# A change to a kernel

A Trainium2 kernel in raw Bass. Each change is traced through the code before it is run; then its result is given, and at the end why.

## The inputs

From the reference program:

~~~python
D_MODEL = 1024
BATCH = 1
SEQ = 128
DEPTH = 2
DEC_BATCH = 1
DEC_SEQ = 512
PAST_LEN = 128
GRID_W = 64
HEAD_DIM = 64
MIX_WIDTH = D_MODEL
GROUP_WIDTH = MIX_WIDTH // 4
N_HEADS_A = GROUP_WIDTH // HEAD_DIM
KV_HEADS_A = 2
Q_PER_KV = N_HEADS_A // KV_HEADS_A
N_HEADS_C = GROUP_WIDTH // HEAD_DIM
N_FOURIER_GROUPS = GROUP_WIDTH // HEAD_DIM
FOURIER_GROUP_DIM = HEAD_DIM
SHORT_CONV = 3
DELTA_CHUNK = 64
Q_BLOCK = 128
ROPE_THETA = 10000.0
D_FF = 2816
N_MOD = 9
EPS = 1e-6
SPLIT_SIZES = (N_HEADS_A * HEAD_DIM, KV_HEADS_A * HEAD_DIM, KV_HEADS_A * HEAD_DIM,
               GROUP_WIDTH, GROUP_WIDTH, GROUP_WIDTH,
               GROUP_WIDTH, GROUP_WIDTH, GROUP_WIDTH, GROUP_WIDTH,
               N_HEADS_C, N_HEADS_C, N_HEADS_C, N_HEADS_C,
               GROUP_WIDTH)
PROJ_WIDTH = sum(SPLIT_SIZES)
kernel_name = 'hybrid_diffusion_parallel_groups_step'
~~~

The reference program's inputs, by name, type and shape:

~~~text
x_prompt: float32 [1, 128, 1024]
x_sample: float32 [1, 512, 1024]
c: float32 [1, 1024]
cache_k: float32 [1, 2, 2, 128, 64]
cache_v: float32 [1, 2, 2, 128, 64]
state_delta: float32 [1, 2, 2, 4, 64, 64]
c_ctx: float32 [1024]
mod_w: float32 [2, 1024, 9216]
mod_b: float32 [2, 9216]
norm_ffn1: float32 [2, 1024]
norm_mix: float32 [2, 1024]
norm_ffn2: float32 [2, 1024]
ffn1_w1: float32 [2, 1024, 2816]
ffn1_w3: float32 [2, 1024, 2816]
ffn1_w2: float32 [2, 2816, 1024]
ffn2_w1: float32 [2, 1024, 2816]
ffn2_w3: float32 [2, 1024, 2816]
ffn2_w2: float32 [2, 2816, 1024]
w_in: float32 [2, 1024, 2576]
w_out: float32 [2, 1024, 1024]
q_norm: float32 [2, 64]
k_norm: float32 [2, 64]
conv_b_w: float32 [2, 3, 256]
conv_c_w: float32 [2, 3, 768]
delta_a_log: float32 [2, 2, 4]
delta_dt_bias: float32 [2, 2, 4]
delta_norm: float32 [2, 64]
final_norm: float32 [1024]
~~~

## The kernel

This version passes the check below. Parts that the changes do not touch are left out, as marked.

~~~python
from contextlib import ExitStack
import concourse.bass as bass
from concourse import mybir
F32 = mybir.dt.float32
F32R = mybir.dt.float32r
ALU = mybir.AluOpType
ACT = mybir.ActivationFunctionType
AX = mybir.AxisListType
P = 128
D = 1024
KC = D // P
DEPTH = 2
CTX, LAT = 128, 512
T = CTX + LAT
NT = T // P
# ... lines 16 to 26 left out
STREAMS = ((0, 0, CTX), (1, CTX, T))
HALVES = ((0, 320), (320, 640))
V_MODB, V_NORM, V_CONVB, V_CONVC, V_QN, V_KN, V_DN = 0, MODC, MODC + 24, MODC + 30, MODC + 48, MODC + 49, MODC + 50
V_ROWS = MODC + 51
C_QA, C_KA, C_VA, C_GB, C_GC, C_XB, C_QC, C_KC, C_VC, C_ZC, C_XD = 0, 2, 3, 4, 6, 8, 10, 12, 14, 16, 18
# ... lines 32 to 39 stand in the diff
T_ROT = T_BC + 7 * 128
T_SC = T_ROT + 128
T_SEL = T_SC + 2
T_ALL = T_SEL + 2
# ... lines 44 to 54 left out
    def __init__(self, sem, per_layer, credit=0):
        self.sem, self.per_layer, self.credit = sem, per_layer, credit
    def at(self, layer, n):
        return layer * self.per_layer + (n + self.credit)
def build(nc, a, tables, mixer_tables, outs):
    with ExitStack() as ctx:
# ... lines 61 to 63 left out
        def at(name, cols, dt=F32, offset=None):
            off = place[0] if offset is None else offset
            t = nc.alloc_sbuf_tensor_at(name, [P, cols], dt, offset=off)
            if offset is None:
                place[0] = off + (cols * 4 + 31) // 32 * 32
            made[name] = off
            return t
        xT = at("xT", KC * T)[:].rearrange("p (c t) -> p c t", c=KC)
        hh = at("hh", KC * T, F32R)[:].rearrange("p (c t) -> p c t", c=KC)
        hl = at("hl", KC * T, F32R)[:].rearrange("p (c t) -> p c t", c=KC)
# ... lines 74 to 76 left out
        PTt = at("PT", 21 * T)
        PT = PTt[:].rearrange("p (c t) -> p c t", c=21)
        pt0 = made["PT"]
        gh = at("gh", 4 * T, F32R, pt0)[:].rearrange("p (g t) -> p g t", g=4)
        gl = at("gl", 4 * T, F32R, pt0 + 4 * T * 4)[:].rearrange("p (g t) -> p g t", g=4)
        PS = PT[:, 20, :]
        tb = at("tb", T_ALL)[:]
# ... lines 84 to 99 left out
        sq7 = ar("sq7", A0, 7 * T + 0)[:, 0:7 * T].rearrange("p (c t) -> p c t", c=7) if A0 + 7 * T <= 12288 else None
        cv = ar("cv", A0 + 7 * T, 2 * T).rearrange("p (b t) -> p b t", b=2)
        rrow = cv
        xcs = ar("xcs", A0, 5 * 256).rearrange("p (t n) -> p t n", t=5)
        kall = ar("kall", A0 + 1280, T)
        vtok = ar("vtok", A0 + 1920, 6 * 128).rearrange("p (t n) -> p t n", t=6)
        pexp = ar("pexp", A0 + 2688, 2 * T).rearrange("p (b t) -> p b t", b=2)
        pTs = ar("pTs", A0 + 3968, T).rearrange("p (k n) -> p k n", k=5)
# ... lines 108 to 111 left out
        def dn(name, off, d, cols):
            return ar(f"{name}{d}", d * 6144 + off, cols)
        dd = []
# ... lines 115 to 122 stand in the diff
        oC = PT[:, 0:2, :]
        ktok = PT[:, 4:6, :].rearrange("p c (t n) -> p c t n", t=NT)
# ... lines 125 to 133 left out
        mraw = [PTt[:, 12 * T + 2048 * m:12 * T + 2048 * (m + 1)].rearrange("p (k n) -> p k n", k=KC) for m in range(2)]
        mrow = PTt[:, 12 * T + 4096:12 * T + 4608].rearrange("p (m n) -> p m n", m=2)
        sil = PT[:, 8:10, :]
        gf = PT[:, 10:12, :]
        gk = lambda i: gsm[:, 40 * i:40 * i + 40].rearrange("p (t e) -> p t e", t=NT)
        G_BETA, G_G, G_GC, G_EG, G_BG, G_KD, G_EGL, G_T = range(8)
# ... lines 140 to 146 stand in the diff
            return ps_all[:, b * 512 + at:b * 512 + at + n]
        def pair(q):
            return ps_all[:, q * 1024 + 192:q * 1024 + 832]
        def tiles5(b):
# ... lines 151 to 156 stand in the diff
            return Event(S(name), per_layer, credit)
        raw_full = [S(f"raw_full{s}") for s in range(3)]
# ... lines 159 to 186 left out
        sp_x = ev("sp_x", 1)
        gt_done, gt_used, gc_done, gc_ready, gexp_ready, gcol_ready = (ev(n, 1) for n in ("gt_done", "gt_used", "gc_done", "gc_ready", "gexp_ready", "gcol_ready"))
# ... lines 189 to 195 stand in the diff
        oc_ready, oc_gate, oc_hi, oc_lo = ev("oc_ready", 1), ev("oc_gate", 1), ev("oc_hi", 1), ev("oc_lo", 1, 1)
        kv_out = ev("kv_out", 32)
# ... lines 198 to 207 left out
        def settle(eng):
            eng.sem_inc(settled, 1)
# ... lines 210 to 216 left out
        def _(sp):
            sp.dma_start(tb, tables).then_inc(tables_in, 16)
# ... lines 219 to 244 left out
            with sp.Fori(0, DEPTH) as l:
# ... lines 246 to 249 left out
                settle(sp)
# ... lines 251 to 287 left out
        def _(pool):
            pool.memset(vrow, 0.0)
            pool.drain().then_inc(vec_zero, 1)
# ... lines 291 to 295 left out
            pool.drain().then_inc(vec_zero, 1)
            def sums(l, st):
                for c in range(1, KC - 1):
# ... lines 299 to 305 stand in the diff
                def vec(row, n, src):
                    pool.dma_start(vrow[row:row + n, :], src).then_inc(vec_in, 16)
# ... lines 308 to 310 left out
                for n, name in enumerate(("norm_ffn1", "norm_mix", "norm_ffn2")):
                    vec(V_NORM + 8 * n, 8, a[name][one].rearrange("o (k p) -> (o k) p", p=P))
                vec(V_CONVB, 6, a["conv_b_w"][one].rearrange("o j (k p) -> (o j k) p", p=P))
                vec(V_CONVC, 18, a["conv_c_w"][one].rearrange("o j (k p) -> (o j k) p", p=P))
# ... lines 315 to 320 stand in the diff
                pool.dma_start(ub, mixer_tables).then_inc(mt_in.sem, 16)
                for g, name in enumerate(("delta_a_log", "delta_dt_bias")):
                    pool.dma_start(adt[32:40, g:g + 1], a[name][one].rearrange("o d (h u) -> (o d h) u", u=1)).then_inc(mt_in.sem, 16)
                pool.wait_ge(bc_used.sem, bc_used.at(l, 7))
                settle(pool)
# ... lines 326 to 330 left out
                settle(pool)
# ... lines 332 to 338 left out
                settle(pool)
                pool.memset(PT[:, 2:4, 0:512], 0.0)
                pool.memset(oC, 0.0)
                pool.drain().then_inc(oz_ready.sem, 1)
                pool.wait_ge(oz_ready.sem, oz_ready.at(l, 1))
                settle(pool)
                for c in range(2):
                    for g in range(2):
# ... lines 347 to 363 stand in the diff
                    pool.wait_ge(dv[d]["ose"].sem, dv[d]["ose"].at(l, 1))
                settle(pool)
# ... lines 366 to 368 left out
                                       Sctx[64 * g:64 * g + 64, :, c, 64 * g:64 * g + 64]).then_inc(st_out.sem, 16)
                with pool.Fori(1, NT) as i:
# ... lines 371 to 377 stand in the diff
                return pe.matmul(out, lhsT, rhs, start=start, stop=stop, skip_group_check=loose)
            def chunk_product(q, u, ks, first_k=None, start=True, stop=True, rhs=None, wait_k=None):
# ... lines 380 to 382 left out
                for i, (wk, mk) in enumerate(ks):
# ... lines 384 to 386 left out
                    for p_, (wt, mv) in enumerate(((wh, mh), (wh, ml), (wl, mh))):
# ... lines 388 to 409 left out
            def modulation_cols(l, n):
                pe.wait_ge(mrow_ready.sem, mrow_ready.at(l, n + 1))
                pe.wait_ge(mcol_used.sem, mcol_used.at(l, n))
                for m in range(2):
                    for c in range(2):
                        mm = fp32(mod_cols[:, 4 * m + 2 * c:4 * m + 2 * c + 2], mrow[:, m, c * P:(c + 1) * P], tcol(T_SEL, 2))
# ... lines 416 to 481 left out
            pe.transpose(bank(4, 128), vrow, ident).then_inc(cond_done, 1)
# ... lines 483 to 487 left out
            with pe.Fori(0, DEPTH) as l:
                pe.wait_ge(vec_in, 16 * 12 * (l + 1))
                pe.wait_ge(acc_used.sem, acc_used.at(l, 0))
                pe.transpose(bank(6, 128), vrow, ident).then_inc(vecT_done.sem, 1)
# ... lines 492 to 544 left out
                pe.transpose(bank(1, 128, 256), ckr, ident).then_inc(tr_done.sem, 1)
                for n, c in enumerate((C_QA, C_QA + 1, C_KA)):
                    fp32(bank(2 + n), tcol(T_ROT), PT[:, c, CTX:T]).then_inc(rot_done.sem, 1)
# ... lines 548 to 607 left out
                settle(pe)
                for t in range(NT):
                    pe.transpose(bank(0, 8, 8 * t), PS[0:8, t * P:(t + 1) * P], ident[0:8, 0:8])
                for t in range(NT):
                    mm = pe.transpose(bank(2, 8, 8 * t), PS[32:40, t * P:(t + 1) * P], ident[32:40, 32:40])
                mm.then_inc(gt_done.sem, 1)
                for k, (chunk) in enumerate((C_KC, C_KC + 1, C_VC, C_VC + 1)):
                    if k >= 2:
                        pe.wait_ge(kv_used.sem, kv_used.at(l, k - 1))
                    for t in range(NT):
                        mm = pe.transpose(tiles5((4, 6)[k % 2])[:, t, :], PT[:, chunk, t * P:(t + 1) * P], ident)
# ... lines 619 to 624 left out
                for t in range(NT):
                    mm = pe.transpose(tiles5(2)[0:8, t, :], gk(G_GC)[:, t, :], ident)
# ... lines 627 to 632 left out
                settle(pe)
                def delta(tiles, n, St):
                    cols = [bass.ds(t * P, P) for t in tiles]
                    h4 = lambda d, b: bank(4 * d + b).rearrange("p (h t) -> p h t", h=4)
                    h2 = lambda d, b: bank(4 * d + b, 256).rearrange("p (c t) -> p c t", c=2)
                    for d in range(2):
                        e = dv[d]
                        if not (isinstance(n, int) and n == 0):
                            pe.wait_ge(e["ose"].sem, e["ose"].at(l, n))
                            settle(pe)
                        for h in range(4):
                            r = 4 * d + h
                            fp32(h4(d, 0)[:, h, :], ident[0:8, r:r + 1].to_broadcast([8, P]), gcr[:, cols[d]])
                        for c in range(2):
                            sel = tb[0:8, T_BC + 128 * (2 * d + c):T_BC + 128 * (2 * d + c) + 128]
                            fp32(bank(4 * d + 1, 128, 128 * c), sel, er[:, cols[d]])
                            mm = fp32(bank(4 * d + 1, 128, 256 + 128 * c), sel, PS[0:8, cols[d]])
                        mm.then_inc(e["bcast"].sem, 1)
                    for d in range(2):
                        b, e = dd[d], dv[d]
                        pe.wait_ge(e["staged"].sem, e["staged"].at(l, n + 1))
                        for h in range(4):
                            g, c = 64 * (h % 2), h // 2
                            fp32(bank(4 * d + 2 + h % 2, P, c * P), b["kst"][g:g + 64, c, :], b["qst"][g:g + 64, c, :])
                            mm = fp32(bank(4 * d + 2 + h % 2, P, 256 + c * P), b["kst"][g:g + 64, c, :], b["kbT"][g:g + 64, c, :])
# ... lines 658 to 695 stand in the diff
                        pe.wait_ge(e["wte"].sem, e["wte"].at(l, n + 1))
# ... lines 697 to 703 stand in the diff
                        b, e = dd[d], dv[d]
                        pe.wait_ge(e["vne"].sem, e["vne"].at(l, n + 1))
                        for c in range(2):
                            fp32(h2(d, 2)[:, c, :], St[:, d, c, :], b["qg"][:, c, :])
                            for g in range(2):
                                fp32(h2(d, 2)[64 * g:64 * g + 64, c, :], b["vnew"][:, c, 64 * g:64 * g + 64], b["AQ"][:, 2 * c + g, :],
                                     False, True, loose=True)
                        for c in range(2):
                            mm = fp32(h2(d, 3)[:, c, :], b["kdec"][:, c, :], b["vnew"][:, c, :])
# ... lines 713 to 716 left out
                for d in range(2):
                    pe.wait_ge(dv[d]["ose"].sem, dv[d]["ose"].at(l, NT))
# ... lines 719 to 731 left out
            for t in range(NT):
                for q in range(2):
# ... lines 734 to 737 left out
                    for c in range(4):
                        mm = pe.transpose(bank(n % 4, 128, c * 128), xT[:, 4 * q + c, t * P:(t + 1) * P], ident)
# ... lines 740 to 742 left out
        def _(act):
            def hi_part(l, s, c, use, un_use, kind, extra=0):
# ... lines 745 to 747 left out
                act.copy(un_view(un[u][0], kind), raw_view(s, c, kind)).then_inc(hi_done[u].sem, 1)
# ... lines 749 to 752 left out
            def roots(l, st):
                act.wait_ge(ss_done.sem, ss_done.at(l, st + 1))
                for lo, hi in HALVES:
                    act.activation(rt[:, lo:hi], pair(0)[:, lo:hi], ACT.Sqrt, bias=tb[:, T_SC + 1:T_SC + 2], scale=1.0 / D).then_inc(rt_ready.sem, 1)
# ... lines 757 to 763 left out
            def modulation(l, n):
                act.wait_ge(mod_free[1].sem, mod_free[1].at(l, n + 1))
                act.wait_ge(mcol_done.sem, mcol_done.at(l, n))
                act.copy(mrow, mod_rows).then_inc(mrow_ready.sem, 1)
            def feed_forward(l, f, ahead=None):
# ... lines 769 to 776 left out
                def chunk(i, c, more, q=0):
# ... lines 778 to 781 left out
                    act.copy(gh[:, bass.ds(2 * (i % 2) + c, 1), :].rearrange("p o t -> p (o t)"), gf[:, c, :]).then_inc(gh_ready.sem, 1)
# ... lines 783 to 806 left out
            for n in range(0, 10, 2):
                act.wait_ge(xt_done, n + 1)
                t, q = n // 2, n % 2
                act.copy(xT[:, 4 * q:4 * q + 4, t * P:(t + 1) * P], bank(n % 4).rearrange("p (c t) -> p c t", c=4)).then_inc(xt_used, 1)
# ... lines 811 to 822 left out
            with act.Fori(0, DEPTH) as l:
# ... lines 824 to 829 left out
                def evac(q, c, s, use):
                    u = 2 * s + c
                    act.wait_ge(unit_done[u].sem, unit_done[u].at(l, UN_MIX + use + 1))
                    act.copy(PT[:, bass.ds(q, 1), :].rearrange("p o t -> p (o t)"), pair(2 + c)).then_inc(acc_used.sem, 1)
# ... lines 834 to 844 left out
                act.copy(PS[0:64, :], pair(2)[0:64, :]).then_inc(acc_used.sem, 1)
                act.drain().then_inc(acc_used.sem, 1)
                act.drain().then_inc(proj_done.sem, 1)
# ... lines 848 to 851 left out
                act.drain()
# ... lines 853 to 856 left out
                act.copy(hh[:, 2:4, :], PT[:, C_GB:C_GB + 2, :]).then_inc(ob_hi.sem, 1)
                act.wait_ge(nr_done.sem, nr_done.at(l, 1))
                act.activation(rrow[0:14, 1, :], pair(0)[0:14, :], ACT.Sqrt, bias=tb[0:14, T_SC + 1:T_SC + 2],
                               scale=tb[0:14, T_SC:T_SC + 1]).then_inc(nq_ready.sem, 1)
                act.wait_ge(tr_done.sem, tr_done.at(l, 1))
                act.copy(vtok[:, 1:5, :], bank(0).rearrange("p (t n) -> p t n", t=4))
                act.copy(vtok[:, 5, :], bank(1, 128))
                act.copy(kct, bank(1, 128, 128))
                act.copy(kall[:, 0:P], bank(1, 128, 256)).then_inc(tr_used.sem, 1)
                def attend(n, latent):
                    w = T if latent else P
# ... lines 868 to 872 left out
                    def out(k):
                        act.wait_ge(pT_done.sem, pT_done.at(l, 4 * n + k + 1))
                        if latent:
                            act.copy(pTs, tiles5(4)).then_inc(pT_used.sem, 1)
                        else:
                            act.copy(pTs[:, 0, :], tiles5(4)[:, 0, :]).then_inc(pT_used.sem, 1)
# ... lines 879 to 889 left out
                for c in range(2):
# ... lines 891 to 893 left out
                    act.copy(xcs, ps_all[:, 0:1280].rearrange("p (t n) -> p t n", t=5)).then_inc(f1_used.sem, 1)
                    act.wait_ge(f2_done.sem, f2_done.at(l, c + 1))
                    act.copy(hh[:, 6 + c, :].rearrange("p (t n) -> p t n", t=5), tiles5(4)).then_inc(f_hi.sem, 1)
# ... lines 897 to 900 left out
                act.drain()
                act.activation(PT[32:40, 9, :], PT[32:40, 9, :], ACT.Exp, scale=-1.0)
                act.drain()
                act.activation(PT[32:40, 9, :], PT[32:40, 9, :], ACT.Ln, bias=ones[32:40, 0:1]).then_inc(e_ln.sem, 1)
                for k in range(4):
                    act.wait_ge(kv_done.sem, kv_done.at(l, k + 1))
                    act.copy((ktok, vtokc)[k // 2][:, k % 2], tiles5((4, 6)[k % 2])).then_inc(kv_used.sem, 1)
# ... lines 908 to 912 left out
                act.copy(gcr.rearrange("p (t n) -> p t n", t=5), tiles5(2)[0:8])
                act.activation(er.rearrange("p (t n) -> p t n", t=5), tiles5(2)[0:8], ACT.Exp).then_inc(gr_used.sem, 1)
                def delta(n):
                    for d in range(2):
                        b, e = dd[d], dv[d]
                        act.wait_ge(e["diff"].sem, e["diff"].at(l, n + 1))
                        act.activation(b["E"], b["E"], ACT.Exp).then_inc(e["decay"].sem, 1)
                    for lv in range(1, LEVELS):
# ... lines 921 to 927 stand in the diff
                        act.mul(b["nwT"], bank(4 * d, 256).rearrange("p (c t) -> p c t", c=2), -1.0).then_inc(e["wte"].sem, 1)
                    for d in range(2):
                        b, e = dd[d], dv[d]
                        act.wait_ge(e["vn"].sem, e["vn"].at(l, n + 1))
                        act.copy(b["vnew"], bank(4 * d + 1, 256).rearrange("p (c t) -> p c t", c=2)).then_inc(e["vne"].sem, 1)
# ... lines 933 to 938 left out
                act.activation(PT[0:14, 9, :], pair(0)[0:14, :], ACT.Sqrt, bias=tb[0:14, T_SC + 1:T_SC + 2],
                               scale=1.0 / HEAD).then_inc(nq_ready.sem, 1)
                act.wait_ge(oc_gate.sem, oc_gate.at(l, 1))
                act.copy(hh[:, 4:6, :], oC).then_inc(oc_hi.sem, 1)
# ... lines 943 to 955 left out
        def _(ve):
            def lo_part(l, s, c, un_use, kind, frees):
                u = 2 * s + c
                ve.wait_ge(hi_done[u].sem, hi_done[u].at(l, un_use + 1))
                ve.tensor_tensor(un_view(un[u][1], kind), raw_view(s, c, kind), un_view(un[u][0], kind).bitcast(F32),
                                 ALU.subtract).then_inc(split_full[u].sem, 1)
                if frees:
                    ve.drain().then_inc(raw_free[s].sem, 1)
            def inverse_roots(l, st):
                for n, (lo, hi) in enumerate(HALVES):
                    ve.wait_ge(rt_ready.sem, rt_ready.at(l, 2 * st + n + 1))
                    ve.reciprocal(ssum[:, lo:hi], rt[:, lo:hi])
                ve.drain()
            def modulation(l, n):
                ve.wait_ge(mcol_done.sem, mcol_done.at(l, n + 1))
                settle(ve)
                ve.tensor_tensor(modT[:, bass.ds(4 * n, 4), :], mod_cols.rearrange("p (c s) -> p c s", c=4),
                                 vcol[:, bass.ds(4 * n, 4)].rearrange("p (c o) -> p c o", o=1).to_broadcast([P, 4, 2]),
                                 ALU.add).then_inc(mcol_used.sem, 1)
            def modulation_ready(st):
                gain = vcol[:, V_NORM + 8 * st:V_NORM + 8 * st + 8].rearrange("p (c o) -> p c o", o=1).to_broadcast([P, KC, 2])
                ve.scalar_tensor_tensor(mA[:, st], modT[:, 24 * st + 8:24 * st + 16, :], 1.0, gain, ALU.add, ALU.mult)
                if st != 1:
                    g = modT[:, 24 * st + 16:24 * st + 24, :]
                    ve.tensor_scalar(g, g, 0.5, None, ALU.mult)
            def norm(l, st):
                def scaled(c):
                    for s, lo, hi in STREAMS:
                        i = ve.scalar_tensor_tensor(t1[:, c % 2, lo:hi], xT[:, c, lo:hi], mA[:, st, c, s:s + 1], ssum[:, lo:hi],
                                                    ALU.mult, ALU.mult)
# ... lines 986 to 988 left out
                for c in range(KC):
# ... lines 990 to 994 left out
                    if c + 2 < KC:
                        ve.drain()
# ... lines 997 to 1002 left out
            def feed_forward(l, f, ahead=None):
# ... lines 1004 to 1011 left out
                def gated(i, c, q=1):
# ... lines 1013 to 1015 left out
                    ve.tensor_tensor(gf[:, c, :], pair(q), sil[:, c, :], ALU.mult).then_inc(gf_ready.sem, 1)
                def gated_lo(i, c):
# ... lines 1018 to 1020 left out
                    ve.tensor_tensor(gl[:, g, :].rearrange("p o t -> p (o t)"), gf[:, c, :],
                                     gh[:, g, :].rearrange("p o t -> p (o t)").bitcast(F32), ALU.subtract).then_inc(g_ready.sem, 1)
# ... lines 1023 to 1055 left out
                if f == 0:
                    ve.drain()
                    modulation_ready(1)
                    modulation_ready(2)
                    ve.drain()
# ... lines 1061 to 1074 left out
            ve.drain().then_inc(x_ready, 1)
# ... lines 1076 to 1081 left out
            with ve.Fori(0, DEPTH) as l:
                ve.wait_ge(vecT_done.sem, vecT_done.at(l, 1))
                ve.tensor_copy(vcol, bank(6, 128))
                ve.drain().then_inc(cond_ready, 1)
# ... lines 1086 to 1088 left out
                ve.drain()
                modulation_ready(0)
                ve.drain()
# ... lines 1092 to 1102 left out
                def conv(dst, src, w):
                    ve.tensor_scalar(dst, src, vcol[:, w(1):w(1) + 1], None, ALU.mult)
                    ve.drain()
                    for _, lo, hi in STREAMS:
                        ve.scalar_tensor_tensor(dst[:, lo + 1:hi], src[:, lo:hi - 1], vcol[:, w(0):w(0) + 1], dst[:, lo + 1:hi], ALU.mult, ALU.add)
                    ve.drain()
# ... lines 1109 to 1115 left out
                for c in range(2):
                    ve.tensor_tensor(PT[:, C_XB + c, :], PT[:, C_XB + c, :], PT[:, C_GC + c, :], ALU.mult)
                    ve.drain()
                    conv(PT[:, C_GC + c, :], PT[:, C_XB + c, :], lambda j, c=c: V_CONVB + 2 * j + c)
                    ve.drain()
# ... lines 1121 to 1135 left out
                for n, c in enumerate((C_QA, C_QA + 1, C_KA)):
# ... lines 1137 to 1139 left out
                    ve.drain()
                    i = ve.tensor_tensor(kall[:, CTX:T] if c == C_KA else PT[:, c, CTX:T], PT[:, c, CTX:T], rtmp, ALU.add)
                    ve.drain()
                ve.drain().then_inc(roped.sem, 1)
                def attend(n, t, latent):
                    w = T if latent else P
                    ve.tensor_copy(qs, PT[:, C_QA:C_QA + 2, bass.ds(t * P, P)]).then_inc(qs_ready.sem, 1)
                    def peak(k):
# ... lines 1148 to 1150 left out
                        ve.drain()
                        ve.tensor_scalar(ast[:, j + 1:j + 2], ast[:, j:j + 1], -HEAD ** -0.5, None, ALU.mult).then_inc(nmax_ready.sem, 1)
                    def scale(k):
# ... lines 1154 to 1156 left out
                        ve.drain()
                        ve.tensor_scalar(pexp[:, k % 2, 0:w], pexp[:, k % 2, 0:w], ast[:, j + 3:j + 4], None, ALU.mult).then_inc(p_ready.sem, 1)
                    def heads_out(c):
# ... lines 1160 to 1163 left out
                        ve.drain()
                        ve.tensor_tensor(hl[:, c, bass.ds(t * P, P)], o, hs.bitcast(F32), ALU.subtract).then_inc(pv_used.sem, 1)
# ... lines 1166 to 1177 left out
                for c in range(2):
                    ve.wait_ge(f_hi.sem, f_hi.at(l, c + 1))
                    ve.tensor_tensor(hl[:, 6 + c, :].rearrange("p (t n) -> p t n", t=5), tiles5(4),
                                     hh[:, 6 + c, :].rearrange("p (t n) -> p t n", t=5).bitcast(F32), ALU.subtract).then_inc(f_lo.sem, 1)
# ... lines 1182 to 1184 left out
                ve.drain()
# ... lines 1186 to 1188 left out
                ve.drain()
                ve.tensor_scalar(PS[32:40, :], PS[32:40, :], adt[32:40, 2:3], -1.0, ALU.mult, ALU.mult).then_inc(rows_ready.sem, 1)
# ... lines 1191 to 1195 left out
                ve.drain()
                ve.tensor_tensor(gk(G_T), bank(1, 40, 40).rearrange("p (t e) -> p t e", t=NT), gk(G_GC), ALU.subtract)
                ve.drain()
                ve.tensor_scalar(gk(G_T), gk(G_T), 0.0, None, ALU.min).then_inc(gc_ready.sem, 1)
                ve.wait_ge(gexp_ready.sem, gexp_ready.at(l, 1))
                ve.tensor_tensor(gk(G_BG), gk(G_BETA), gk(G_EG), ALU.mult)
                ve.drain().then_inc(gcol_ready.sem, 1)
                ve.wait_ge(kv_used.sem, kv_used.at(l, 4))
                ve.wait_ge(gr_used.sem, gr_used.at(l, 1))
                ve.wait_ge(oz_ready.sem, oz_ready.at(l, 1))
                def delta(tiles, n, St):
# ... lines 1207 to 1213 stand in the diff
                    for d in range(2):
                        b, e = dd[d], dv[d]
                        ve.wait_ge(e["bcast"].sem, e["bcast"].at(l, n + 1))
                        settle(ve)
                        for h in range(4):
                            i = ve.scalar_tensor_tensor(b["E"][:, h, :], b4(d, 0)[:, h, :], col(G_GC, d, h), negm(d), ALU.subtract, ALU.min)
                        i.then_inc(e["diff"].sem, 1)
# ... lines 1221 to 1223 left out
                        ve.tensor_tensor(b["qg"], bb[:, 0], PT[:, C_QC:C_QC + 2, cols[d]], ALU.mult)
                        ve.tensor_tensor(b["kbT"], bb[:, 1], PT[:, C_KC:C_KC + 2, cols[d]], ALU.mult).then_inc(e["staged"].sem, 1)
                    for d in range(2):
                        b, e = dd[d], dv[d]
                        ve.wait_ge(e["decay"].sem, e["decay"].at(l, n + 1))
# ... lines 1229 to 1240 stand in the diff
                            i = ve.tensor_tensor(b[dst].rearrange("p c (g n) -> p c g n", g=2),
# ... lines 1242 to 1255 stand in the diff
                        ve.tensor_tensor(oC[:, :, cols[d]], oC[:, :, cols[d]], bank(4 * d + 2, 256).rearrange("p (c t) -> p c t", c=2), ALU.add)
                        for c in range(2):
                            for g in range(2):
                                r = slice(64 * g, 64 * g + 64)
                                sv = St[r, d, c, r]
                                i = ve.scalar_tensor_tensor(sv, sv, col(G_EGL, d, 2 * c + g, 64 * g, 64 * g + 64),
                                                            ps_all[r, (4 * d + 3) * 512 + 128 * c + 64 * g:(4 * d + 3) * 512 + 128 * c + 64 * g + 64],
                                                            ALU.mult, ALU.add)
                        i.then_inc(e["ose"].sem, 1)
                        ve.drain()
                delta((0, 0), 0, Sctx)
                ve.wait_ge(st_in, 48 + 64 * (l + 1))
                settle(ve)
                with ve.Fori(1, NT) as i:
                    delta((i, NT - i), i, Slat)
                ve.drain().then_inc(oc_ready.sem, 1)
                ve.wait_ge(nq_ready.sem, nq_ready.at(l, 2))
                ve.reciprocal(PT[0:14, 8, :], PT[0:14, 9, :]).then_inc(nrow_ready.sem, 1)
                for c in range(2):
                    ve.wait_ge(bc_done.sem, bc_done.at(l, 8 + c))
                    ve.scalar_tensor_tensor(oC[:, c, :], oC[:, c, :], vcol[:, V_DN:V_DN + 1], pair(1 + c % 2), ALU.mult, ALU.mult).then_inc(bc_used.sem, 1)
                ve.drain()
                ve.tensor_tensor(oC, oC, PT[:, C_ZC:C_ZC + 2, :], ALU.mult).then_inc(oc_gate.sem, 1)
                ve.wait_ge(oc_hi.sem, oc_hi.at(l, 1))
                ve.tensor_tensor(hl[:, 4:6, :], oC, hh[:, 4:6, :].bitcast(F32), ALU.subtract).then_inc(oc_lo.sem, 1)
# ... lines 1281 to 1293 left out
            for c in range(KC):
                ve.scalar_tensor_tensor(xT[:, c, :], xT[:, c, :], fcol[:, c:c + 1], ssum, ALU.mult, ALU.mult).then_inc(fin_x, 1)
# ... lines 1296 to 1307 left out
def _tables():
    import numpy as np
    p = np.arange(P)
    tb = np.zeros((P, T_ALL))
# ... lines 1312 to 1322 stand in the diff
    tb[:, T_TRI + P:T_TRI + 2 * P] = j >= i
    for c in range(7):
        for g in range(2):
            r = 2 * c + g
            tb[64 * g:64 * g + 64, T_SUM + 14 * c + r] = 1
            tb[r, T_BC + 128 * c + 64 * g:T_BC + 128 * c + 64 * g + 64] = HEAD ** -0.5 if c >= 5 else 1
            tb[r, T_SC] = 1.0 / HEAD if c < 3 else 1
    tb[:, T_SC + 1] = EPS
    for g in range(4):
        for s in range(2):
            tb[32 * g + s, T_SEL + s] = 1
    q = HEAD // 4
    rot = np.zeros((P, P))
# ... lines 1336 to 1340 left out
    tb[:, T_ROT:T_ROT + P] = rot
    ub = np.zeros((P, U_ALL))
    inv = (np.float32(10000.0) ** (-np.arange(q, dtype=np.float32) / np.float32(q))).astype(np.float32)
    tok = np.arange(LAT)
    for m in range(P):
        f = m % HEAD
        pos = (tok // 64 if f < HEAD // 2 else tok % 64).astype(np.float32)
        ang = (pos * inv[f % q]).astype(np.float32).astype(np.float64)
        ub[m, U_COS:U_COS + LAT] = np.cos(ang)
        ub[m, U_SIN:U_SIN + LAT] = np.sin(ang)
    f = np.arange(HEAD)
    w = 2 * np.pi * (f[:, None] * f[None, :] % HEAD) / HEAD
    for g in range(2):
        r = slice(64 * g, 64 * g + 64)
        ub[r, U_DFT + 64 * g:U_DFT + 64 * g + 64] = np.cos(w)
        ub[r, U_DFT + P + 64 * g:U_DFT + P + 64 * g + 64] = np.sin(w)
    for n, uc, us in ((LAT, U_CL, U_SL), (CTX, U_CC, U_SCX)):
        k = np.arange(n)
        w = 2 * np.pi * (k[:, None] * k[None, :] % n) / n
        s = 1 / np.sqrt(n * HEAD)
        for t in range(n // P):
            ub[:, uc + t * n:uc + (t + 1) * n] = np.cos(w[t * P:(t + 1) * P]) * s
            ub[:, us + t * n:us + (t + 1) * n] = -np.sin(w[t * P:(t + 1) * P]) * s
    return tb.astype(np.float32), ub.astype(np.float32)
# ... lines 1365 to 1367 left out
_OUTS = [(1, CTX, D), (1, LAT, D), (1, DEPTH, 2, CTX, HEAD), (1, DEPTH, 2, CTX, HEAD), (1, DEPTH, 2, 4, HEAD, HEAD)]
def kernel(**inputs):
    import numpy as np
# ... lines 1371 to 1374 left out
    for name in _INS:
        arrays[name] = np.ascontiguousarray(inputs[name])
        args[name] = nc.dram_tensor(name, arrays[name].shape, F32, kind="ExternalInput").ap()
    extra = []
    for name, value in zip(("tables", "mixer_tables"), _tables()):
        arrays[name] = value
        extra.append(nc.dram_tensor(name, value.shape, F32, kind="ExternalInput").ap())
# ... lines 1382 to 1385 left out
~~~

## The check

Each version is built for the chip and then run in the instruction-level simulator with its race detector on. The run must end, and the outputs must be finite and agree with the reference within bounds. A version can fail by a data race, a semaphore race, a deadlock, NaN or inf, wrong values, a read of memory that it has not written, or a refusal by the build. The simulator fills memory that was never written with NaN and refuses most reads of bytes that still belong to an earlier tile.

## Change 1, to the kernel above

~~~diff
--- before.py
+++ after.py
@@ -32,8 +32,11 @@
 COL_ROWS = 2304
 COL_XD = 2320
 LEVELS = 7
+TT_TILE = 2 * LEVELS - 1
 NORMS = (C_QA, C_QA + 1, C_KA, C_KC, C_KC + 1, C_QC, C_QC + 1)
-T_ID, T_ONE, T_MASK, T_NEG, T_TRI, T_SUM, T_BC, T_ROT = 0, 128, 256, 256 + 2 * LEVELS * 128, 0, 0, 0, 0
+T_ID, T_ONE, T_MASK = 0, 128, 256
+T_IDC = T_MASK + 2 * (LEVELS - 1) * 64
+T_NEG = T_IDC + 64
 T_TRI = T_NEG + 256
 T_SUM = T_TRI + 256
 T_BC = T_SUM + 98
@@ -115,8 +118,9 @@
         for d in range(2):
             f4 = lambda n, o: dn(n, o, d, 512).rearrange("p (h t) -> p h t", h=4)
             f2 = lambda n, o: dn(n, o, d, 256).rearrange("p (c t) -> p c t", c=2)
-            dd.append(dict(E=f4("dE", 0), AQ=f4("dAQ", 512), LT=f4("dLT", 1024), B0=f4("dB0", 1536), B1=f4("dB1", 2048),
-                           Y=f4("dY", 2560), T=f4("dT", 3072), TT=f4("dTT", 3584), kbg=f2("dkbg", 4096), vb=f2("dvb", 4352),
+            d4 = lambda n, o: dn(n, o, d, 256).rearrange("p (h t) -> p h t", h=4)
+            dd.append(dict(E=f4("dE", 0), AQ=f4("dAQ", 512), LT=d4("dLT", 1024), LTO=d4("dLTO", 1280), B0=d4("dB0", 1536), B1=d4("dB1", 1792),
+                           Y=d4("dY", 2304), T=d4("dT", 2560), TT=d4("dTT", 2816), TTF=f4("dTTF", 3072), kbg=f2("dkbg", 4096), vb=f2("dvb", 4352),
                            kdec=f2("dkdec", 4608), nwT=f2("dnwT", 4864), vnew=f2("dvnew", 5120), qg=f2("dqg", 5376),
                            kbT=f2("dkbT", 5632), kst=f2("dkst", 5888)))
             dd[d]["qst"] = f2("dqst", 2048)
@@ -140,7 +144,8 @@
         def tcol(c, n=128):
             return tb[:, c:c + n]
         ident, ones = tcol(T_ID), tcol(T_ONE)
-        mask = lambda d, lv: tcol(T_MASK + (d * LEVELS + lv) * 128)
+        mask = lambda d, lv: tcol(T_MASK + (d * (LEVELS - 1) + lv) * 64, 64)
+        half = (slice(0, 64), slice(64, 128))
         negm = lambda d: tcol(T_NEG + 128 * d)
         tri = lambda d: tcol(T_TRI + 128 * d)
         def bank(b, n=512, at=0):
@@ -151,6 +156,8 @@
             return ps_all[:, b * 512 + 384:b * 512 + 1024].rearrange("p (t n) -> p t n", t=5)
         mod_rows = ps_all[:, 4 * 512:6 * 512].rearrange("p (m n) -> p m n", m=2)[:, :, 0:BLK]
         mod_cols = bank(7, 8)
+        def c4(d, b):
+            return bank(4 * d + b, 256).rearrange("p (h t) -> p h t", h=4)
         def S(name):
             return ctx.enter_context(nc.semaphore(name))
         def ev(name, per_layer, credit=0):
@@ -189,7 +196,7 @@
         gr_done, gr_used, kv_done, kv_used = ev("gr_done", 1), ev("gr_used", 1), ev("kv_done", 4), ev("kv_used", 4)
         oz_ready = ev("oz_ready", 1)
         dv = [dict((n, ev(f"{n}{d}", k * NT)) for n, k in (
-            ("bcast", 1), ("diff", 1), ("decay", 1), ("staged", 1), ("gram", 1), ("lt", 1), ("bm", LEVELS), ("b1", 1), ("tt", LEVELS),
+            ("bcast", 1), ("diff", 1), ("decay", 1), ("staged", 1), ("gram", 1), ("lt", 1), ("bm", LEVELS - 1), ("b1", 1), ("tt", TT_TILE),
             ("y", LEVELS - 1), ("ye", LEVELS - 1), ("p1", LEVELS - 2), ("p2", LEVELS - 1), ("kb", 1),
             ("wt", 1), ("wte", 1), ("vn", 1), ("vne", 1), ("os", 1), ("ose", 1))) for d in range(2)]
         st_out = ev("st_out", 16 * 4)
@@ -299,7 +306,6 @@
                     pool.wait_ge(sq_ready.sem, sq_ready.at(l, 8 * st + c + 1))
                     pool.tensor_tensor(ssum, sqr[:, 0, :] if c == 1 else ssum, sqr[:, c % 2, :], ALU.add).then_inc(sum_ready.sem, 1)
                     pool.drain()
-            sums(0, 0)
             pool.wait_ge(cond_ready, 1)
             with pool.Fori(0, DEPTH) as l:
                 one = bass.ds(l, 1)
@@ -315,6 +321,7 @@
                 for v, name in ((V_QN, "q_norm"), (V_KN, "k_norm"), (V_DN, "delta_norm")):
                     for g in range(2):
                         pool.dma_start(vrow[v:v + 1, g * HEAD:(g + 1) * HEAD], a[name][one]).then_inc(vec_in, 16)
+                sums(l, 0)
                 sums(l, 1)
                 pool.wait_ge(proj_done.sem, proj_done.at(l, 1))
                 settle(pool)
@@ -347,17 +354,21 @@
                         pool.dma_start(Slat[64 * g:64 * g + 64, :, c, 64 * g:64 * g + 64],
                                        a["state_delta"][0, one, :, 2 * c + g].rearrange("o d k v -> (o k) d v")).then_inc(st_in, 16)
                 def tile(n):
-                    for lv in range(LEVELS):
+                    for lv in range(LEVELS - 1):
                         for d in range(2):
                             b, e = dd[d], dv[d]
                             if lv == 0:
                                 pool.wait_ge(e["lt"].sem, e["lt"].at(l, n + 1))
+                            if lv == 0 and isinstance(n, int):
+                                settle(pool)
+                                pool.memset(b["TTF"][half[1 - d], :, 64 * d:64 * d + 64], 0.0)
+                                pool.drain()
                             if lv >= 3:
                                 pool.wait_ge(e["y"].sem, e["y"].at(l, (LEVELS - 1) * n + lv - 2))
                             if lv == 2:
-                                pool.wait_ge(e["tt"].sem, e["tt"].at(l, LEVELS * n + 1))
+                                pool.wait_ge(e["tt"].sem, e["tt"].at(l, TT_TILE * n + 2))
                             pool.tensor_tensor(b["B0" if lv % 2 == 0 else "B1"], b["LT"],
-                                               mask(d, lv).rearrange("p (o n) -> p o n", o=1).to_broadcast([P, 4, 128]),
+                                               mask(d, lv).rearrange("p (o n) -> p o n", o=1).to_broadcast([P, 4, 64]),
                                                ALU.mult).then_inc(e["bm"].sem, 1)
                 tile(0)
                 for d in range(2):
@@ -371,7 +382,7 @@
                     tile(i)
                 pool.wait_ge(st_out.sem, st_out.at(l, 64))
                 sums(l, 2)
-                sums(l, 3)
+            sums(DEPTH, 0)
         @block.tensor
         def _(pe):
             def fp32(out, lhsT, rhs, start=True, stop=True, loose=False):
@@ -658,38 +669,60 @@
                         mm.then_inc(e["gram"].sem, 1)
                     for d in range(2):
                         b, e = dd[d], dv[d]
-                        pe.wait_ge(e["bm"].sem, e["bm"].at(l, LEVELS * n + 1))
+                        pe.wait_ge(e["bm"].sem, e["bm"].at(l, (LEVELS - 1) * n + 1))
                         pe.wait_ge(e["diff"].sem, e["diff"].at(l, n + 1))
+                        settle(pe)
                         for h in range(4):
-                            mm = fp32(h4(d, 0)[:, h, :], b["B0"][:, h, :], ident)
+                            for r in half:
+                                mm = fp32(c4(d, 0)[r, h, :], b["B0"][r, h, :], tb[r, T_IDC:T_IDC + 64])
                         mm.then_inc(e["b1"].sem, 1)
-                    for lv in range(1, LEVELS):
+                    for lv in range(1, LEVELS - 1):
                         for d in range(2):
                             b, e = dd[d], dv[d]
-                            pe.wait_ge(e["bm"].sem, e["bm"].at(l, LEVELS * n + lv + 1))
-                            pe.wait_ge(e["tt"].sem, e["tt"].at(l, LEVELS * n + lv))
+                            pe.wait_ge(e["bm"].sem, e["bm"].at(l, (LEVELS - 1) * n + lv + 1))
+                            pe.wait_ge(e["tt"].sem, e["tt"].at(l, TT_TILE * n + 2 * lv - 1))
                             if lv == 1:
                                 pe.wait_ge(e["lt"].sem, e["lt"].at(l, n + 1))
+                            settle(pe)
                             for h in range(4):
-                                mm = fp32(h4(d, 1)[:, h, :], b["B0" if lv % 2 == 0 else "B1"][:, h, :], b["T"][:, h, :])
+                                for r in half:
+                                    mm = fp32(c4(d, 1)[r, h, :], b["B0" if lv % 2 == 0 else "B1"][r, h, :], b["T"][r, h, :])
                             mm.then_inc(e["y"].sem, 1)
                         for d in range(2):
                             b, e = dd[d], dv[d]
                             pe.wait_ge(e["ye"].sem, e["ye"].at(l, (LEVELS - 1) * n + lv))
-                            if lv < LEVELS - 1:
-                                for h in range(4):
-                                    mm = fp32(h4(d, 2)[:, h, :], b["TT"][:, h, :], b["Y"][:, h, :])
-                                mm.then_inc(e["p1"].sem, 1)
+                            pe.wait_ge(e["tt"].sem, e["tt"].at(l, TT_TILE * n + 2 * lv))
+                            settle(pe)
                             for h in range(4):
-                                mm = fp32(h4(d, 3)[:, h, :], b["Y"][:, h, :], b["TT"][:, h, :])
+                                for r in half:
+                                    mm = fp32(c4(d, 2)[r, h, :], b["TT"][r, h, :], b["Y"][r, h, :])
+                            mm.then_inc(e["p1"].sem, 1)
+                            for h in range(4):
+                                for r in half:
+                                    mm = fp32(c4(d, 3)[r, h, :], b["Y"][r, h, :], b["TT"][r, h, :])
                             mm.then_inc(e["p2"].sem, 1)
                     for d in range(2):
                         b, e = dd[d], dv[d]
+                        pe.wait_ge(e["tt"].sem, e["tt"].at(l, TT_TILE * n + 2 * LEVELS - 3))
+                        settle(pe)
+                        for h in range(4):
+                            mm = fp32(c4(d, 1)[half[1 - d], h, :], b["LTO"][half[d], h, :], b["T"][half[d], h, :])
+                        mm.then_inc(e["y"].sem, 1)
+                    for d in range(2):
+                        b, e = dd[d], dv[d]
+                        pe.wait_ge(e["ye"].sem, e["ye"].at(l, (LEVELS - 1) * n + LEVELS - 1))
+                        pe.wait_ge(e["tt"].sem, e["tt"].at(l, TT_TILE * n + 2 * LEVELS - 2))
+                        settle(pe)
+                        for h in range(4):
+                            mm = fp32(c4(d, 3)[half[d], h, :], b["Y"][half[1 - d], h, :], b["TT"][half[1 - d], h, :])
+                        mm.then_inc(e["p2"].sem, 1)
+                    for d in range(2):
+                        b, e = dd[d], dv[d]
                         pe.wait_ge(e["kb"].sem, e["kb"].at(l, n + 1))
-                        pe.wait_ge(e["tt"].sem, e["tt"].at(l, LEVELS * n + LEVELS))
+                        pe.wait_ge(e["tt"].sem, e["tt"].at(l, TT_TILE * n + TT_TILE))
                         for h in range(4):
                             g, c = 64 * (h % 2), h // 2
-                            mm = fp32(h2(d, 0)[g:g + 64, c, :], b["kbg"][:, c, g:g + 64], b["TT"][:, h, :])
+                            mm = fp32(h2(d, 0)[g:g + 64, c, :], b["kbg"][:, c, g:g + 64], b["TTF"][:, h, :])
                         mm.then_inc(e["wt"].sem, 1)
                     for d in range(2):
                         b, e = dd[d], dv[d]
@@ -697,7 +730,7 @@
                         for c in range(2):
                             fp32(h2(d, 1)[:, c, :], b["nwT"][:, c, :], St[:, d, c, :])
                             for g in range(2):
-                                mm = fp32(bank(4 * d + 1, 64, 128 * c + 64 * g), b["TT"][:, 2 * c + g, :], b["vb"][:, c, 64 * g:64 * g + 64],
+                                mm = fp32(bank(4 * d + 1, 64, 128 * c + 64 * g), b["TTF"][:, 2 * c + g, :], b["vb"][:, c, 64 * g:64 * g + 64],
                                           False, True, loose=True)
                         mm.then_inc(e["vn"].sem, 1)
                     for d in range(2):
@@ -921,7 +954,8 @@
                         for d in range(2):
                             b, e = dd[d], dv[d]
                             act.wait_ge(e["y"].sem, e["y"].at(l, (LEVELS - 1) * n + lv))
-                            act.copy(b["Y"], bank(4 * d + 1).rearrange("p (h t) -> p h t", h=4)).then_inc(e["ye"].sem, 1)
+                            r = slice(0, P) if lv < LEVELS - 1 else half[1 - d]
+                            act.copy(b["Y"][r], c4(d, 1)[r]).then_inc(e["ye"].sem, 1)
                     for d in range(2):
                         b, e = dd[d], dv[d]
                         act.wait_ge(e["wt"].sem, e["wt"].at(l, n + 1))
@@ -1207,7 +1241,7 @@
                     cols = [bass.ds(t * P, P) for t in tiles]
                     ds1 = [bass.ds(t, 1) for t in tiles]
                     b4 = lambda d, k: bank(4 * d + k).rearrange("p (h t) -> p h t", h=4)
-                    id4 = ident.rearrange("p (o n) -> p o n", o=1).to_broadcast([P, 4, P])
+                    id4 = tcol(T_IDC, 64).rearrange("p (o n) -> p o n", o=1).to_broadcast([P, 4, 64])
                     def col(k, d, h, p0=0, p1=P):
                         c = gsm[p0:p1, 40 * k:40 * k + 40].rearrange("p (t e) -> p t e", t=NT)
                         return c[:, ds1[d], 4 * d + h:4 * d + h + 1].rearrange("p o e -> p (o e)")
@@ -1229,12 +1263,15 @@
                         ve.wait_ge(e["gram"].sem, e["gram"].at(l, n + 1))
                         gram = ps_all[:, (4 * d + 2) * 512:(4 * d + 4) * 512].rearrange("p (g k c t) -> p k c g t", g=2, k=2, c=2)
                         cg = lambda x: x.rearrange("p (c g) t -> p c g t", c=2)
-                        ve.tensor_tensor(cg(b["LT"]), gram[:, 1], cg(b["E"]), ALU.mult).then_inc(e["lt"].sem, 1)
+                        for k, r in enumerate(half):
+                            ve.tensor_tensor(cg(b["LT"])[r], gram[r, 1, :, :, half[k]], cg(b["E"])[r, :, :, half[k]], ALU.mult)
+                        ve.tensor_tensor(cg(b["LTO"])[half[d]], gram[half[d], 1, :, :, half[1 - d]],
+                                         cg(b["E"])[half[d], :, :, half[1 - d]], ALU.mult).then_inc(e["lt"].sem, 1)
                         ve.tensor_tensor(cg(b["AQ"]), gram[:, 0], cg(b["E"]), ALU.mult)
                     for d in range(2):
                         b, e = dd[d], dv[d]
                         ve.wait_ge(e["b1"].sem, e["b1"].at(l, n + 1))
-                        ve.tensor_tensor(b["T"], id4, b4(d, 0), ALU.subtract)
+                        ve.tensor_tensor(b["T"], id4, c4(d, 0), ALU.subtract).then_inc(e["tt"].sem, 1)
                         ve.tensor_tensor(b["TT"], id4, b["B0"], ALU.subtract).then_inc(e["tt"].sem, 1)
                         for src, k, dst in ((ktok, G_BG, "kbg"), (vtokc, G_BETA, "vb"), (ktok, G_KD, "kdec")):
                             g = gk(k)[:, ds1[d], 4 * d:4 * d + 4].rearrange("p o h -> p (o h)").rearrange("p (c g u) -> p c g u", c=2, g=2)
@@ -1242,14 +1279,22 @@
                                                  src[:, :, ds1[d], :].rearrange("p c o n -> p c (o n)").rearrange("p c (g n) -> p c g n", g=2),
                                                  g.to_broadcast([P, 2, 2, HEAD]), ALU.mult)
                         i.then_inc(e["kb"].sem, 1)
-                    for lv in range(1, LEVELS):
+                    for lv in range(1, LEVELS - 1):
                         for d in range(2):
                             b, e = dd[d], dv[d]
-                            if lv < LEVELS - 1:
-                                ve.wait_ge(e["p1"].sem, e["p1"].at(l, (LEVELS - 2) * n + lv))
-                                ve.tensor_tensor(b["T"], b["T"], b4(d, 2), ALU.subtract)
+                            ve.wait_ge(e["p1"].sem, e["p1"].at(l, (LEVELS - 2) * n + lv))
+                            ve.tensor_tensor(b["T"], b["T"], c4(d, 2), ALU.subtract).then_inc(e["tt"].sem, 1)
                             ve.wait_ge(e["p2"].sem, e["p2"].at(l, (LEVELS - 1) * n + lv))
-                            ve.tensor_tensor(b["TT"], b["TT"], b4(d, 3), ALU.subtract).then_inc(e["tt"].sem, 1)
+                            ve.tensor_tensor(b["TT"], b["TT"], c4(d, 3), ALU.subtract).then_inc(e["tt"].sem, 1)
+                    ve.drain()
+                    for d in range(2):
+                        b, e = dd[d], dv[d]
+                        for k, r in enumerate(half):
+                            ve.tensor_copy(b["TTF"][r, :, half[k]], b["TT"][r])
+                    for d in range(2):
+                        b, e = dd[d], dv[d]
+                        ve.wait_ge(e["p2"].sem, e["p2"].at(l, (LEVELS - 1) * n + LEVELS - 1))
+                        ve.tensor_scalar(b["TTF"][half[d], :, half[1 - d]], c4(d, 3)[half[d]], -1.0, None, ALU.mult).then_inc(e["tt"].sem, 1)
                     for d in range(2):
                         b, e = dd[d], dv[d]
                         ve.wait_ge(e["os"].sem, e["os"].at(l, n + 1))
@@ -1312,11 +1357,14 @@
     tb[:, T_ID:T_ID + P] = np.eye(P)
     tb[:, T_ONE:T_ONE + P] = 1
     j, i = p[:, None], p[None, :]
-    for lv in range(LEVELS):
+    own = lambda m: np.concatenate([m[:64, :64], m[64:, 64:]])
+    for lv in range(LEVELS - 1):
         n = 2 ** lv
         m = ((i // (2 * n)) == (j // (2 * n))) & (j // n % 2 == 0) & (i // n % 2 == 1)
-        tb[:, T_MASK + lv * P:T_MASK + (lv + 1) * P] = m
-        tb[:, T_MASK + (LEVELS + lv) * P:T_MASK + (LEVELS + lv + 1) * P] = m.T
+        for d in range(2):
+            at = T_MASK + (d * (LEVELS - 1) + lv) * 64
+            tb[:, at:at + 64] = own(m if d == 0 else m.T)
+    tb[:, T_IDC:T_IDC + 64] = own(np.eye(P))
     tb[:, T_NEG:T_NEG + P] = np.where(i >= j, 0, -1e30)
     tb[:, T_NEG + P:T_NEG + 2 * P] = np.where(i <= j, 0, -1e30)
     tb[:, T_TRI:T_TRI + P] = j <= i
~~~

### Trace

1. Hunks in order.
- Constants: `TT_TILE = 13`, 64-column masks for six levels, a compact identity at `T_IDC`, `T_NEG` moved.
- Buffers: `LT, LTO, B0, B1, Y, T, TT` become 256 columns, and `TTF` is 512.
- Helpers: `mask`, `half`, and `c4` over the first 256 columns of a bank.
- Events: `bm` 6 per tile, `tt` 13.
- Pool: `sums(0, 0)` and `sums(l, 3)` become `sums(l, 0)` in the loop and `sums(DEPTH, 0)` after it; `tile` runs six levels and gains a memset of `TTF`.
- PE: 64x64 products in banks 4d to 4d+3, a separate last level, `TTF` in the last products.
- ACT: half-width final `Y`.
- VE: half-wise `LT`, `LTO`, split `tt` increments, assembly of `TTF`.
- Tables rebuilt to match.

2. Tables. `T_IDC = 256 + 768 = 1024`, `T_NEG = 1088`, and the later offsets are derived from it. Level 5 has n = 32 and 2n = 64, so levels 0 to 5 lie within the diagonal 64-blocks, which `own` stacks on partitions. The slot `(d * 6 + lv) * 64` agrees between `mask` and `_tables`. The dropped level has n = 64: rows 0-63 against columns 64-127 for d=0, transposed for d=1. Names zeroed in the old tuple, such as `T_ROT`, are assigned below before use.

3. Buffer map per direction, in columns: E 0, AQ 512, LT 1024, LTO 1280, B0 1536, B1 1792, qst 2048-2304, Y 2304, T 2560, TT 2816, TTF 3072-3584, kbg 4096. Nothing overlaps, and `qst` no longer shares with `B1`. The largest column is unchanged.

4. Shapes of the VE writes. `gram[r, 1, :, :, half[k]]` is [64,2,2,64]; `cg(b["LT"])[r]` and `cg(b["E"])[r, :, :, half[k]]` are the same. One operand is in PSUM and one in SBUF, all starting at partition 0 or 64 together. For d=0, `LTO` holds partitions 0-63 with columns 64-127 of the product, which is the dropped mask; for d=1 the mirror. PE reads `b["LTO"][half[d]]` only, so no unwritten half is read.

5. Algebra. LT is the transpose of L. Level 0 gives `T = I - B0^T` and `TT = I - B0`. Then Y = L·T, p1 = T·Y, p2 = Y^T·TT, and all are block diagonal through level 5. Last level: the contraction over `half[d]` gives Y rows in `half[1-d]`. Contracting those with `TT[half[1 - d]]` gives a block on partitions `half[d]` with columns `half[1-d]`. The store `TTF[half[d], :, half[1-d]]` with factor -1.0 is that block. Signs and places agree.

6. `tt` count. Level 0 gives 1 (T) and 2 (TT). Level lv gives 2lv+1 and 2lv+2, so level 5 gives 11 and 12, and the final store gives 13. PE at lv=1 waits 1 before y and 2 before p1; at lv=3 it waits 5 and 6; at lv=5, 9 and 10. Final y waits `2 * LEVELS - 3` = 11, final p2 waits 12, `wt` waits 13. In tile 4 the base is 52 and the last value 65, equal to 13·NT, so the next layer starts level. Pool at lv=2 waits for 2, which covers the reads of `B0` by b1 and by TT.

7. Other counts. y: five in the loop plus one is 6; ACT runs lv 1 to 6 and makes 6 `ye`. p1: 5 = LEVELS-2. p2: 5+1 = 6, and VE's last wait is 6n+6. `bm`: 6 produced, waited up to 6n+6 at lv=5. Could VE's copies before its last p2 wait hold PE? PE's final y and p2 need T and TT at 11 and 12, both issued before them. No cycle.

8. PSUM reuse. b1 writes bank 4d after `diff`, so VE has read the broadcast. p1 at lv=1 writes bank 4d+2, where AQ's gram lay; it waits tt 2, from an instruction after AQ in VE's strict FIFO. p1 at lv+1 waits tt 2lv+2, after VE read banks 2 and 3 of level lv. y at lv+1 follows the `ye` wait of lv, so ACT has left bank 4d+1. The final p2 changes row tile for the quadrants of `half[d]`, but tt 12 means that VE has consumed the level 5 product, so the earlier write has ended. `wt` in bank 4d follows tt 1; the state products in banks 2 and 3 follow tt 13.

9. Within one `for r in half` pair, row tiles 0 and 64 write one bank on partitions 0-63 and 64-127. Is that a bank conflict? The Trainium skill's PSUM page quotes AWS that different row tiles must not access one bank at the same time, while its measured failures for two row tiles are in one bank x quadrant. These outputs never share a quadrant. Each product is its own start-and-stop group, and `first_mm` clears only the quadrants written, so no partial sum is lost. The quoted wording leaves a small risk.

10. SBUF reuse. T's update waits for p1, behind y's read of T; TT's waits for p2, behind both reads. The prior value of each was waited on by PE through `tt`, so VE's read after its own write has a semaphore chain. ACT's next Y waits for a y issued after the preceding p2, and the PE page has MATMULs completing in program order. Pool's `B1` at lv=1 of a new tile waits for `lt`, after the gram that follows level 5; lv>=3 waits for y(lv-2).

11. `TTF` bytes. Diagonal quarters come from two VE copies, with `ve.drain()` after the last TT write. The off quarter comes from the tt-13 store. The remaining quarter is partitions `half[1-d]`, columns 64d to 64d+63, exactly the memset. It is written for the integer `tile(0)` in each layer, and later tiles leave it alone. Does PE read it too early? The memset is followed by `pool.drain()` and then by the multiply that raises `bm`, on which PE waits. Are old readers of the arena done? `lt` follows VE's wait for PE's `gram` and ACT's `decay`. Next-tile copies follow VE's wait for `os`, issued by PE after its `TTF` products. Closed.

12. The moved sums. Old `sums(l, 3)` waits `sq_ready.at(l, 24 + c + 1)`. If it stood for the next layer's norm 0, the period is 24 and `at(l + 1, c + 1)` is the same value; `sums(DEPTH, 0)` equals the old last call. The event's declaration is left out. The order of sums is unchanged; only the vector DMAs now precede sum 0. In layer 1 those overwrite `vrow` after `sums(0, 2)`, long after the layer 0 transpose.

13. At start-up, `pool.wait_ge(cond_ready, 1)` now precedes sums 0. Could ACT block on `sum_ready` before the work that leads to `cond_ready`? PE's `cond_done` transpose stands before its loop, but ACT lines 811-822 and VE lines 1076-1081 are left out. No printed line closes a cycle. It would be a hang if ACT squared before the conditioning that `cond_ready` needs; this stays open.

14. Weighing. Algebra, counts, reuse and the unwritten quarter all close. The riskiest new access is PE's full read of `TTF`, closed by the `bm` wait behind the drained memset together with tt 13. What remains is the unseen prologue order and the row-tile wording. The forecast is a pass.

Verdict before the run: it passes the check (chance of passing: 77 in 100).

### Result

The version passed the check.

## Why change 1 passed

A near version failed with a data race:

~~~text
RaceCondition: Serialization hazard (Pool instruction with Q7 core 0 writing SBUF partitions 64-79 then Pool instruction with Q7 core 4 writing SBUF partitions 64-79): the earlier instruction is Pool instruction #48 and engine Pool is only synchronized with Pool instructions through #43 when the current instruction issues; two Q7 cores both reading, or both writing, the same 16 SBUF partitions at the same time can corrupt data and hang the Pool engine (seen on trn2 hardware). Make the Pool engine wait for the earlier instruction's completion before it issues the current one.
Earlier instruction:
[cut]
~~~

From that version to this one:

~~~diff
--- before.py
+++ after.py
@@ -363,4 +363,5 @@
                                 settle(pool)
                                 pool.memset(b["TTF"][half[1 - d], :, 64 * d:64 * d + 64], 0.0)
+                                pool.drain()
                             if lv >= 3:
                                 pool.wait_ge(e["y"].sem, e["y"].at(l, (LEVELS - 1) * n + lv - 2))
~~~

The most fragile place is Pool's new `pool.memset(b["TTF"][half[1 - d], :, 64 * d:64 * d + 64], 0.0)`. For d=0 it covers partitions 64-127. Its start is 64, so Q7 core 0 writes 64-79. The multiply that follows starts at partition 0 and spans all 128, so core 4 writes 64-79 there.

The bytes differ (`TTF` against `B0`), but the message states the deciding rule: two Q7 cores must not both write the same 16 partitions at once. The Trainium skill's GPSIMD page adds that consecutive Pool instructions are no barrier between cores.

`pool.drain()` between the two keeps it right. The only difference in the near version is that this line is missing. Its message names core 0 writing 64-79, then core 4 writing 64-79, with Pool synchronised through #43 and the earlier instruction at #48. The printed ids are not mapped to code, so the pair is likely the d=0 memset and the level-0 multiply. For d=1 the memset starts at partition 0, the same core map as the multiply, so that pair does not conflict.

PE's later read of the zeroed quarter is a separate matter, behind the `bm` wait and tt 13.

The trace in hindsight. The forecast was right. Step 11 decided it, but it used the drain only to order the memset before PE's read: "The memset is followed by `pool.drain()` and then by the multiply that raises `bm`". The core overlap on partitions 64-79, the real risk there, was not examined, and step 14 repeats that gap. Recounted: 13 `tt` increments per tile, 65 per layer, and six each of `y`, `ye`, `p2` and `bm`. Steps 12 and 13 rest partly on left-out lines; the result settles that the moved sums cause no hang or wrong value in the simulator. The row-tile wording in step 9 stays open for the chip (not run).

To carry over. When a change adds a Pool compute instruction whose operand starts at a partition other than 0, count the Q7 cores from that start. Check that a drain or completion wait separates it from neighbouring Pool instructions in which another core also reads, or also writes, the same 16 partitions (both reading, or both writing), even when the bytes differ.
